# A change to a kernel

A Trainium2 kernel in raw Bass. Each change is traced through the code before it is run; then its result is given, and at the end why.

## The inputs

From the reference program:

~~~python
D_MODEL = 2048
BATCH = 1
SEQ = 256
DEPTH = 1
CHUNK = 64
D_PLE = 256
FOX_HEAD_DIM = 64
FOX_WIDTH = D_MODEL // 2
FOX_HEADS = FOX_WIDTH // FOX_HEAD_DIM
Q_BLOCK = 128
SSD_HEAD_DIM = 64
SSD_WIDTH = D_MODEL // 2
SSD_HEADS = SSD_WIDTH // SSD_HEAD_DIM
SSD_GROUPS = 2
SSD_STATE = 128
SSD_CONV = 4
SSD_CONV_DIM = SSD_WIDTH + 2 * SSD_GROUPS * SSD_STATE
MIX_WIDTH = FOX_WIDTH + SSD_WIDTH
IN_SPLITS = [
    FOX_WIDTH,
    FOX_WIDTH,
    FOX_WIDTH,
    FOX_HEADS,
    SSD_WIDTH,
    SSD_GROUPS * SSD_STATE,
    SSD_GROUPS * SSD_STATE,
    SSD_WIDTH,
    SSD_HEADS,
]
IN_COLS = int(sum(IN_SPLITS))
D_FF = 5632
FFN_CONV = 3
EPS = 1e-6
kernel_name = "hybrid_fox_ssd_convffn_ple"
_drawn_inputs = setup_inputs
def setup_inputs(seed: int = 0) -> dict:
    key = jax.random.key(seed)
    ks = jax.random.split(key, 24)
    f32 = jnp.float32
    def nrm(k, shape, scale):
        return jax.random.normal(k, shape, f32) * scale
    def gain(k, shape):
        return 1.0 + 0.05 * jax.random.normal(k, shape, f32)
    dt0 = jnp.exp(jax.random.uniform(ks[8], (DEPTH, SSD_HEADS), f32,
                                     np.log(1e-3).astype(np.float32), np.log(1e-1).astype(np.float32)))
    dt_bias = dt0 + jnp.log(-jnp.expm1(-dt0))
    return {
        "x": jax.random.normal(ks[0], (BATCH, SEQ, D_MODEL), f32),
        "p": jax.random.normal(ks[1], (DEPTH, BATCH, SEQ, D_PLE), f32),
        "mix_norm_w": gain(ks[2], (DEPTH, D_MODEL)),
        "w_in": nrm(ks[3], (DEPTH, D_MODEL, IN_COLS), D_MODEL ** -0.5),
        "fox_forget_bias": jax.random.uniform(ks[4], (DEPTH, FOX_HEADS), f32, 1.0, 4.0),
        "ssd_conv_w": nrm(ks[5], (DEPTH, SSD_CONV, SSD_CONV_DIM), SSD_CONV ** -0.5),
        "ssd_conv_b": nrm(ks[6], (DEPTH, SSD_CONV_DIM), 0.02),
        "ssd_dt_bias": dt_bias,
        "ssd_A_log": jnp.log(jax.random.uniform(ks[7], (DEPTH, SSD_HEADS), f32, 1.0, 16.0)),
        "ssd_D": gain(ks[9], (DEPTH, SSD_HEADS)),
        "ssd_norm_w": gain(ks[10], (DEPTH, SSD_WIDTH)),
        "w_out": nrm(ks[11], (DEPTH, MIX_WIDTH, D_MODEL), MIX_WIDTH ** -0.5),
        "ffn_norm_w": gain(ks[12], (DEPTH, D_MODEL)),
        "w_gate_up": nrm(ks[13], (DEPTH, D_MODEL, 2 * D_FF), D_MODEL ** -0.5),
        "ffn_conv_w": nrm(ks[14], (DEPTH, FFN_CONV, D_FF), FFN_CONV ** -0.5),
        "ffn_conv_b": nrm(ks[15], (DEPTH, D_FF), 0.02),
        "w_down": nrm(ks[16], (DEPTH, D_FF, D_MODEL), D_FF ** -0.5),
        "ple_norm_w": gain(ks[17], (DEPTH, D_MODEL)),
        "w_ple_gate": nrm(ks[18], (DEPTH, D_MODEL, D_MODEL), D_MODEL ** -0.5),
        "w_ple_proj": nrm(ks[19], (DEPTH, D_PLE, D_MODEL), D_PLE ** -0.5),
        "final_norm_w": gain(ks[20], (D_MODEL,)),
    }
def setup_inputs(seed=0):
    import zlib
    import numpy as np
    out = dict(_drawn_inputs(seed))
    spreads = {}
    factors = {'ssd_conv_b': 3.428, 'ffn_conv_b': 6.964, 'ple_norm_w': 8.0}
    for name, (base, spread) in spreads.items():
        noise = np.random.default_rng([zlib.crc32(name.encode()), seed]).standard_normal(out[name].shape)
        drawn = base * np.exp(spread * noise) if base else spread * noise
        out[name] = __import__('jax').numpy.asarray(drawn.astype(out[name].dtype))
    for name, factor in factors.items():
        out[name] = (out[name] * factor).astype(out[name].dtype)
    return out
~~~

## The kernel

This version passes the check below. Parts that the changes do not touch are left out, as marked.

~~~python
from contextlib import ExitStack
import concourse.bass as bass
from concourse import mybir
F32 = mybir.dt.float32
F32R = mybir.dt.float32r
BF16 = mybir.dt.bfloat16
ALU = mybir.AluOpType
ACT = mybir.ActivationFunctionType
AX_X = mybir.AxisListType.X
P = 128
EPS = 1e-6
MASKED = -1e30
RING = 4
CHUNK = 1024
COLS = 512
# ... lines 16 to 20 left out
def build(nc, x, p, mix_norm_w, w_in, fox_forget_bias, ssd_conv_w, ssd_conv_b, ssd_dt_bias, ssd_A_log,
          ssd_D, ssd_norm_w, w_out, ffn_norm_w, w_gate_up, ffn_conv_w, ffn_conv_b, w_down, ple_norm_w,
          w_ple_gate, w_ple_proj, final_norm_w, out):
    _, T, D = x.shape
    TT = T // P
# ... lines 26 to 29 left out
    HD = W // H
# ... lines 31 to 37 left out
    KC = ssd_conv_w.shape[1]
# ... lines 39 to 41 left out
    KU = KD // 2
# ... lines 43 to 50 left out
    class Group:
        def __init__(self, name, view, col, operand, banks, chunks, by_token=False, cols=COLS):
            self.name, self.view, self.col, self.operand = name, view, col, operand
            self.banks, self.chunks, self.by_token, self.cols = banks, chunks, by_token, cols
            self.wide = cols < COLS
    SET_A, SET_B, SET_C, SET_D = (2, 3), (4, 5), (0, 1), (6, 7)
    KP = KD // 2
# ... lines 58 to 60 left out
    for n, c in in_cols:
        banks = lambda: (SET_A, SET_B)[len(in_groups) % 2]
        if n == "q0" or n[0] == "v":
            in_groups.append(Group(n, win_v, c, "h", banks(), KP, n[0] == "v"))
        else:
            for i in range(2):
                in_groups.append(Group(n + "ab"[i], win_v, c + i * HALF, "h", banks(), KP // 2, cols=HALF))
    wide_names = [g.name for g in in_groups if g.wide]
    assert in_groups[-1].banks == SET_A
    OUT_SETS, DOWN_SETS = (SET_B, SET_A, SET_C, SET_D), (SET_C, SET_A, SET_B, SET_D)
    out_groups = [Group(f"o{i}", wout_v, COLS * i, "mix", b, KP, by_token=True) for i, b in enumerate(OUT_SETS)]
    halves = [(g, 0, KP // 2) for g in range(3)] + [(g, KP // 2, KP) for g in range(3)] + [(3, 0, KP)]
    front = [(g, c) for g in in_groups for c in range(g.chunks)]
    front += [(out_groups[g], c) for g, a, b in halves for c in range(a, b)]
    n_ffn = len(front)
    n_down = n_ffn + NU * KU
    KDN = FT // 2
# ... lines 78 to 83 stand in the diff
        pg = Group(f"pg{i}", wpg_v, COLS * i, "h", GATE_BANKS[i % 2], KP, by_token=True)
        tail += [(pg, c) for c in range(KP)]
        tail.insert(-(KP - PROJ_AT), (Group(f"pp{i}", wpp_v, COLS * i, "p", PROJ_BANKS, 1, by_token=True), 0))
    n_last = n_ple + (NDN - 1) * (KP + 1)
    assert n_ffn % RING == 0 and n_down % RING == 0 and n_ple % RING == 0 and NU % 2 == 0 and KU % RING == 0 and KDN % RING == 2
    X_PIECES = [(0, 1), (1, 2)] + [(a, a + 2) for a in range(2, KD // 2, 2)]
    def last_of(steps, base):
        return {g.name: base + i for i, (g, c) in enumerate(steps)}
    done = last_of(front, 0) | last_of(tail, n_ple)
    ctx = ExitStack()
    with ctx:
        def sb(name, shape, dt=F32):
            return ctx.enter_context(nc.sbuf_tensor(name, shape, dt))
        def sem(name):
            return ctx.enter_context(nc.semaphore(name))
        xtok = sb("xtok", [P, TT, D])
# ... lines 100 to 109 left out
        rms_col = sb("rms_col", [P, TT])
# ... lines 111 to 115 left out
        eps = sb("eps", [P, 1])
        arena = (nc.sbuf_base + 63) // 64 * 64
        top = [0]
        def at(name, shape, dt=F32, offset=None):
            size = 4 if dt != BF16 else 2
            for n in shape[1:]:
                size *= n
            offset = top[0] if offset is None else offset
            top[0] = max(top[0], (offset + size + 31) // 32 * 32)
            assert arena + top[0] <= nc.sbuf_usable_end, (name, arena + top[0], nc.sbuf_usable_end)
            return nc.alloc_sbuf_tensor_at(name, shape, dt, offset=arena + offset)
        K1 = 1024
# ... lines 128 to 166 left out
        for place in (40 * K1, 8 * FT * T):
            turn_blocks.append(at(f"turn_blocks{len(turn_blocks)}", [P, TT, COLS], offset=place))
            turned_cols.append(at(f"turned_cols{len(turned_cols)}", [P, TT * NB, MT, BLK], offset=place + 4 * K1))
        turn_dram = nc.dram_tensor("turn_dram", [TT, P, COLS], F32)
        x_squares = at("x_squares", [P, D], offset=0)
        ptok = at("ptok", [P, TT, DP], offset=56 * K1)
        par_rows = at("par_rows", [P, 3, P], offset=58 * K1)
        mix_rows = at("mix_rows", [KD, P], offset=60 * K1)
        scan_keep, cum = at("scan_keep", [2 * H, T], offset=64 * K1), at("cum", [2 * H, T], offset=65 * K1)
        fd_raw = at("fd_raw", [4 * H, T], offset=66 * K1)
        fdt = at("fdt", [P, 6, TT, 2 * H], offset=70 * K1)
        bias_tok, a_tok = (at(n, [P, 2 * H], offset=70 * K1 + (12 + i) * 8 * H) for i, n in enumerate(("bias_tok", "a_tok")))
        idle_in = at("idle_in", [P, COLS], BF16, offset=72 * K1)
        mixHi, mixLo = at("mixHi", [P, KD, T], F32R, 0), at("mixLo", [P, KD, T], F32R, 16 * K1)
# ... lines 181 to 184 left out
        gate_out = at("gate_out", [P, 2, T])
        silu_g = at("silu_g", [P, 2, T])
        unit_spare = at("unit_spare", [P, COLS])
        flat = lambda t: t[:, :, :].rearrange("p a t -> p (a t)")
        unit_tok, unit_blocks = (flat(sumsq), flat(sq)), (flat(rms), unit_spare[:, :])
        unit_dram = nc.dram_tensor("unit_dram", [TT, P, COLS], F32)
        gate_x = at("gate_x", [P, TT, COLS], offset=16 * K1)
# ... lines 192 to 202 stand in the diff
        o = 2 * KD
        par_ssdn, o = par[:, 0, o:o + WT], o + WT
        par_cb, o = par[:, 0, o:o + CT], o + CT
        par_fb = par[:, 0, o:o + FT]
        par_spans = (o + FT, KC * CT + FT, 2 * FT)
        assert max(par_spans) <= P
        par_cw = [par[:, 1, i * CT:(i + 1) * CT] for i in range(KC)]
        par_fw = [par[:, 1, KC * CT:KC * CT + FT], par[:, 2, 0:FT], par[:, 2, FT:2 * FT]]
        w_landed = [sem(f"w_landed{s}") for s in range(RING)]
        w_hi_made, w_lo_made, w_used = sem("w_hi_made"), sem("w_lo_made"), sem("w_used")
        first_landed, first_hi_made, first_lo_made = map(sem, ("first_landed", "first_hi_made", "first_lo_made"))
        gain_landed, gain_turned, gain_copied = sem("gain_landed"), sem("gain_turned"), sem("gain_copied")
        par_landed, p_landed = sem("par_landed"), sem("p_landed")
        tables_loaded, idle_in_made = sem("tables_loaded"), sem("idle_in_made")
        x_landed = [sem(f"x_landed{j}") for j in range(len(X_PIECES))]
        fd_landed, small_landed, alog_landed = sem("fd_landed"), sem("small_landed"), sem("alog_landed")
        pool_step, consts_made, masks_made = sem("pool_step"), sem("consts_made"), sem("masks_made")
        par_turned, par_copied, p_turned, p_hi_made, p_lo_made = map(
            sem, ("par_turned", "par_copied", "p_turned", "p_hi_made", "p_lo_made"))
        x_turned, x_new = sem("x_turned"), sem("x_new")
        blocks_made, blocks_out, cols_landed = sem("blocks_made"), sem("blocks_out"), sem("cols_landed")
        h_hi_made, h_lo_made = sem("h_hi_made"), sem("h_lo_made")
        x_squared, x_summed, root_made, rms_col_made, rms_spread, rms_made = map(
            sem, ("x_squared", "x_summed", "root_made", "rms_col_made", "rms_spread", "rms_made"))
        dve_evac = sem("dve_evac")
        part_made, part_added, qk_scaled, qk_landed, conv_first = map(
            sem, ("part_made", "part_added", "qk_scaled", "qk_landed", "conv_first"))
        conv_step, silu_made = sem("conv_step"), sem("silu_made")
        xs_turned, xdt_made, xdt_hi_made, xdt_lo_made = map(sem, ("xs_turned", "xdt_made", "xdt_hi_made", "xdt_lo_made"))
        cb_ready, cb_copied = sem("cb_ready"), sem("cb_copied")
        wfd_hi_made, wfd_lo_made, fd_ready, fd_step, fd_abs, fd_exp, a_exp = map(
            sem, ("wfd_hi_made", "wfd_lo_made", "fd_ready", "fd_step", "fd_abs", "fd_exp", "a_exp"))
        fd_copied, fd_turned, falls_made, falls_turned, cum_made, cum_turned = map(
            sem, ("fd_copied", "fd_turned", "falls_made", "falls_turned", "cum_made", "cum_turned"))
        fox_rows_made, dt_copied = sem("fox_rows_made"), sem("dt_copied")
        d_paired = sem("d_paired")
        ssd_rows_made, ssd_rows_out, falls_bounded = sem("ssd_rows_made"), sem("ssd_rows_out"), sem("falls_bounded")
        q_filled, fox_rows_out, fox_rows_landed = sem("q_filled"), sem("fox_rows_out"), sem("fox_rows_landed")
        spread_landed = [sem(f"spread_landed{s}") for s in range(ROWS_AHEAD)]
        v_hi_made, v_lo_made = sem("v_hi_made"), sem("v_lo_made")
        s_ready, max_made, prob_made, inv_made, prob_normed, prob_turned, prob_hi_made, prob_lo_made = map(
            sem, ("s_ready", "max_made", "prob_made", "inv_made", "prob_normed", "prob_turned", "prob_hi_made", "prob_lo_made"))
        o_ready, y_part_made, y_made = map(sem, ("o_ready", "y_part_made", "y_made"))
        decay_made, m_made, m_hi_made, m_lo_made, yo_ready, yo_part_made, y_summed, ys_made = map(
            sem, ("decay_made", "m_made", "m_hi_made", "m_lo_made", "yo_ready", "yo_part_made", "y_summed", "ys_made"))
        z_scaled, z_made, gated, y_squared, y_sums_made, y_root_made, y_rms_made, y_normed = map(
            sem, ("z_scaled", "z_made", "gated", "y_squared", "y_sums_made", "y_root_made", "y_rms_made", "y_normed"))
        mix_hi_made, mix_lo_made = sem("mix_hi_made"), sem("mix_lo_made")
        ffn_step, ffn_silu, ffn_act, ffn_hi, gate_out_free = map(
            sem, ("ffn_step", "ffn_silu", "ffn_act", "ffn_hi", "gate_out_free"))
        unit_left, unit_turned, unit_out, unit_landed = map(
            sem, ("unit_left", "unit_turned", "unit_out", "unit_landed"))
        gain_fin_landed, stored = sem("gain_fin_landed"), sem("stored")
# ... lines 256 to 261 stand in the diff
            if n >= RING:
                sp.wait_ge(w_lo_made, n + RING * q - RING + 1)
            sp.dma_start(w_raw[:, n % RING, :].rearrange("p (a c) -> p a c", a=src.shape[1]), src).then_inc(w_landed[n % RING], 16)
        def load_unit_chunk(sp, n, src, q=0):
            if n >= RING:
                sp.wait_ge(w_lo_made, n + RING * q - RING + 1)
            for a in range(2):
# ... lines 269 to 274 left out
        def parts(n):
            if n_last <= n < n_last + KP - 1:
                return last_hi[:, n - n_last, :], last_lo[:, n - n_last, :]
            return w_hi[:, n % RING, :], w_lo[:, n % RING, :]
        def make_hi(act, n, q=0):
            act.wait_ge(*landed(n, q))
            if RING <= n < n_last:
                act.wait_ge(w_used, n + RING * q - RING + 1)
            elif n >= n_last + KP - 1:
                act.wait_ge(w_used, n_last)
            act.activation(parts(n)[0], w_raw[:, n % RING, :], ACT.Copy).then_inc(w_hi_made, 1)
        def make_lo(dve, n, q=0):
            dve.wait_ge(w_hi_made, n + RING * q + 1)
            hi, lo = parts(n)
            dve.tensor_tensor(lo, w_raw[:, n % RING, :], hi, ALU.subtract).then_inc(w_lo_made, 1)
# ... lines 290 to 292 left out
        def multiply_by_pass(pe, n, tiles, bank_of, hi_made, lo_made, turn=None):
            def one_pass(parts_, part):
                for i, k, m, start, stop in tiles:
                    dst = ps[:, bank_of[m // 2], (m % 2) * T:(m % 2) * T + T]
                    mm = pe.matmul(dst, parts_[:, n % RING, i * P:(i + 1) * P], h_parts[:, k, part, :],
# ... lines 298 to 310 left out
        def multiply_wide(pe, n, both_of, bank_of, first, last, q=0):
            pe.wait_ge(w_lo_made, n + RING * q + 1)
            tiles = CHUNK // P
            for i in range(tiles):
                k, m = divmod(i, len(bank_of))
                both = both_of(k)
                hi, lo = (w[:, n % RING, i * P:(i + 1) * P] for w in (w_hi, w_lo))
                pe.matmul(ps[:, bank_of[m], T:2 * T], lo, both[:, 0, :],
                          start=first and k == 0, stop=False, skip_group_check=True)
                mm = pe.matmul(ps[:, bank_of[m], :], hi, both.rearrange("p b t -> p (b t)"),
                               start=False, stop=last and k == tiles // len(bank_of) - 1, skip_group_check=True)
            return mm.then_inc(w_used, 1)
        def pair_tiles(first, last):
            return [(kk, m, first and kk == 0, last and kk == 1) for kk in range(2) for m in range(MT)]
        UNIT_BANKS = (SET_C, SET_A)
# ... lines 326 to 350 left out
        def carry_back(sp, norm, i):
            n = carried_before(norm, i)
            sp.wait_ge(blocks_out, 16 * (n + 1))
            if i > 0:
                sp.wait_ge(h_lo_made, norm * KD + MT * i)
            by_quarter = turn_dram.rearrange("t (i k) (j c) -> j k (t i) c", k=BLK, j=NB)
            for j in range(NB):
# ... lines 358 to 364 stand in the diff
                return multiply_wide(pe, n, lambda k: h_parts[:, 4 * c + k, :, :], g.banks, first, last)
            pe.wait_ge(w_lo_made, n + 1)
            order = [(kk, t) for t in range(TT) for kk in range(2)] if last else [(kk, t) for kk in range(2) for t in range(TT)]
# ... lines 368 to 383 stand in the diff
        evacuated |= {f"o{i}": (x_new, TT * (i + 1)) for i in range(NDN)}
        evacuated |= {f"dn{i}": (x_new, TT * (NDN + i + 1)) for i in range(NDN)}
        part_freed = {n: (conv_step, CONV_STEPS * i + 1) for i, n in enumerate(n for n in wide_names if n[0] in "bx")}
        qk_names = [n for n in wide_names if n[0] in "qk"]
        part_freed |= {n: (qk_landed, 32 * (i + 1)) for i, n in enumerate(qk_names)}
        part_freed |= {n: (z_scaled, i + 1) for i, n in enumerate(n for n in wide_names if n[0] == "z")}
        def part_of(g):
# ... lines 391 to 395 left out
        def wait_banks(pe, name, banks):
            waits = {}
            for b in banks:
# ... lines 399 to 401 left out
                bank_user[b] = evacuated[name]
# ... lines 403 to 413 left out
        def plan():
# ... lines 415 to 454 left out
            a0 = end["v0"]
# ... lines 456 to 484 left out
        GROUP = KP + 1
# ... lines 486 to 494 left out
        TURN_BANK, SPARE_BANK = 6, 7
        X_BANKS = (0, 1, 6, 7)
        XS_BANKS = (0, 1, 6, 7)
# ... lines 498 to 500 left out
        def _(sp):
            as_rows = lambda a: a.rearrange("(r p) -> r p", p=P)
            x_v = x[0].rearrange("(t p) n -> p t n", p=P)
            for j, (a, b) in enumerate(X_PIECES):
                cols = slice(2 * a * P, 2 * b * P)
# ... lines 506 to 556 left out
            for g in range(NDN):
                n0 = n_down + g * KDN
                cols = slice(g * COLS, (g + 1) * COLS)
                peeled = 14
                for c in range(peeled):
# ... lines 562 to 567 left out
                    elif c == CARRY_OUT:
                        carry_out(sp, 2, g - 1)
                    elif c == CARRY_BACK:
                        carry_back(sp, 2, g - 1)
                    load_chunk(sp, n0 + c, wdn_v[:, 2 * c:2 * c + 2, cols])
                with sp.Fori(0, (KDN - peeled) // RING) as q:
                    for j in range(RING):
                        load_chunk(sp, n0 + peeled + j, wdn_v[:, bass.ds(q * (2 * RING) + 2 * (peeled + j), 2), cols], q)
            for i, (g, c) in enumerate(tail):
                if i == LAST_OUT:
                    carry_out(sp, 2, NDN - 1)
                if i == LAST_BACK:
                    carry_back(sp, 2, NDN - 1)
                load_chunk(sp, n_ple + i, chunk_of(g, c))
# ... lines 582 to 593 stand in the diff
            steps = [0]
            def link(ins):
                steps[0] += 1
                ins.then_inc(pool_step, 1)
            def linked():
                pool.wait_ge(pool_step, steps[0])
            def select(dst, src, keep, fill, base, per_partition, per_column, n):
                return pool.affine_select(out=dst, in_=src, compare_op=keep, fill=fill, base=base,
# ... lines 602 to 608 left out
            pool.memset(eps[:, :], EPS).then_inc(consts_made, 1)
# ... lines 610 to 678 left out
        def _(pe):
# ... lines 680 to 687 left out
            def turn_x(b):
# ... lines 689 to 693 left out
                for kk in range(2):
                    for t in range(TT):
                        k = 2 * b + kk
                        mm = pe.transpose(ps[:, X_BANKS[b % len(X_BANKS)], kk * T + t * P:kk * T + t * P + P],
# ... lines 698 to 715 left out
            def turn_par():
                pe.wait_ge(par_landed, 16 * 12)
                pe.wait_ge(h_lo_made, KD)
                for i, r in enumerate(par_spans):
                    mm = pe.transpose(ps[:, 1, i * P:i * P + r], par_rows[0:r, i, :], ident[0:r, 0:r])
                mm.then_inc(par_turned, 1)
            def turn_p():
                pe.wait_ge(p_landed, 16)
                pe.wait_ge(h_lo_made, KD)
                for kk in range(2):
                    for t in range(TT):
                        mm = pe.transpose(ps[:, 0, kk * T + t * P:kk * T + t * P + P],
                                          ptok[:, t, kk * P:(kk + 1) * P], ident[:, :])
                mm.then_inc(p_turned, 1)
            def spread_rms(norm, bank):
                pe.wait_ge(rms_col_made, norm + 1)
                for t in range(TT):
                    mm = pe.matmul(ps[:, bank, t * P:(t + 1) * P], rms_col[:, t:t + 1].to_broadcast([P, P]), ident[:, :],
# ... lines 734 to 775 left out
            def fox(i):
                if 2 <= i < H + 2:
# ... lines 778 to 781 left out
                    for b in range(3):
                        mm = pe.transpose(ps[:, TURN_BANK, b * P:(b + 1) * P], prob[:, h % 2, b * P:(b + 1) * P], ident[:, :])
                    mm.then_inc(prob_turned, 1)
                if i >= 3:
# ... lines 786 to 791 left out
                    for n, (probs, width, t) in enumerate(VALUE_ORDER):
                        a, b, dst = ((0, T, 0), (T, 3 * P, P))[t]
                        mm = pe.matmul(ps[0:width, s_bank(h + 1), dst:T], v_parts[:, t, h, 0:width], probs[:, h % 2, a:b],
# ... lines 795 to 814 left out
            def ssd(i):
                if i >= 2:
# ... lines 817 to 822 left out
                    for n, (m, width, t) in enumerate(STATE_ORDER):
                        a, b, dst = ((0, T, 0), (T, 3 * P, P))[t]
                        mm = pe.matmul(ps[0:width, s_bank(h), dst:T], xdt_parts[:, t, h, 0:width], m[:, h % 2, a:b],
                                       start=n == 0, stop=n in (1, 3), skip_group_check=True)
                    mm.then_inc(yo_ready, 1)
            def turn_xs(half):
# ... lines 829 to 835 left out
                for t in range(TT):
                    for j in range(WT // 2):
                        mm = pe.transpose(ps[:, XS_BANKS[TT * half + t], j * P:(j + 1) * P],
# ... lines 839 to 863 left out
            def ffn_chunk(n, k, half, q=0):
                pe.wait_ge(w_lo_made, n + RING * q + 1)
                first, last = k == 0, k == KU - 1
                order = [(kk, t) for t in range(TT) for kk in range(2)] if last else [(kk, t) for kk in range(2) for t in range(TT)]
                for kk, t in order:
                    hi, lo = (w[:, n % RING, kk * COLS:(kk + 1) * COLS] for w in (w_hi, w_lo))
                    dst = ps[:, UNIT_BANKS[half][t], :]
# ... lines 871 to 873 left out
                    mm = pe.matmul(dst, b, hi, start=False, stop=last and kk == 1)
                mm.then_inc(w_used, 1)
            for j in range(2):
                for k in range(KU):
                    if j == 0:
                        if k == 0:
                            pe.wait_ge(*evacuated["o2"])
                        pe.wait_ge(h_lo_made, KD + 2 * k + 2)
                    elif k == 0:
                        pe.wait_ge(*evacuated["o1"])
# ... lines 884 to 890 left out
            for g in range(NDN):
                n0 = n_down + g * KDN
                def chunk(j):
                    n = n0 + j
                    first, last = j == 0, j == KDN - 1
                    pe.wait_ge(w_lo_made, n + 1)
                    order = [(kk, t) for t in range(TT) for kk in range(2)] if last else [(kk, t) for kk in range(2) for t in range(TT)]
                    for kk, t in order:
                        a, b = (o_[:, 2 * j + kk, t * P:(t + 1) * P] for o_ in (actHi, actLo))
                        hi, lo = (w[:, n % RING, kk * COLS:(kk + 1) * COLS] for w in (w_hi, w_lo))
                        dst = ps[:, DOWN_SETS[g][t], :]
                        pe.matmul(dst, a, hi, start=first and kk == 0, stop=False)
                        pe.matmul(dst, a, lo, start=False, stop=False)
                        mm = pe.matmul(dst, b, hi, start=False, stop=last and kk == 1)
                    return mm.then_inc(w_used, 1)
# ... lines 906 to 912 left out
            for n, (g, c) in enumerate(tail):
                i = n // GROUP
                if g.name[:2] == "pg" and c == 0:
                    if i < 2:
                        pe.wait_ge(*evacuated[f"dn{i}"])
                    else:
                        pe.wait_ge(ple_sig, TT * (i - 1))
                if g.name[:2] == "pp":
                    if i == 0:
                        pe.wait_ge(*evacuated["dn2"])
                    else:
                        pe.wait_ge(ple_mul, TT * i)
# ... lines 925 to 933 stand in the diff
                return act.activation(dst, src, ACT.Copy, scale=scale)
            def make_h(norm, k, gain):
                if norm > 0:
                    source, landings = carried_x(norm, k)
                    act.wait_ge(cols_landed, landings)
                    copy(by_block(hHi[:, k, :]), source, gain[:, k:k + 1]).then_inc(h_hi_made, 1)
                    return
                source, turn = turned_x(k)
                act.wait_ge(x_turned, turn)
                copy(hHi[:, k, :], source, gain[:, k:k + 1]).then_inc(h_hi_made, 1)
            def square_columns(norm, i):
                for t in range(TT):
# ... lines 946 to 948 left out
                    act.activation(sq[:, :, :], xtok[:, t, i * COLS:(i + 1) * COLS], ACT.Square,
                                   accum_out=x_ssq[:, norm - 1, t, i:i + 1]).then_inc(x_squared, 1)
            def root_x(norm):
                if norm == 0:
                    act.wait_ge(x_squared, TT)
                    act.wait_ge(tables_loaded, 1)
                else:
                    act.wait_ge(x_summed, norm)
                act.activation(root[:, T:T + TT], x_sum[:, norm, :], ACT.Sqrt, bias=eps[:, :], scale=1.0 / D).then_inc(root_made, 1)
            def conv_silu(u):
                act.wait_ge(conv_step, CONV_STEPS * (u + 1))
                dst = bcT[:, 2 * u:2 * u + 2, :] if u < 2 else xsT[:, 2 * (u - 2):2 * (u - 2) + 2, :]
                act.activation(dst, conv_out[:, u % 2, :, :], ACT.Silu).then_inc(silu_made, 1)
            def leave_v(g):
                act.wait_ge(w_used, done[g.name] + 1)
                half = int(g.name[1])
                heads = slice(half * H // 2, (half + 1) * H // 2)
                for t in range(TT):
                    act.activation(v_parts[:, t, heads, 0:HD], ps[:, g.banks[t], :].rearrange("p (h d) -> p h d", d=HD),
                                   ACT.Copy, scale=rms_col[:, t:t + 1]).then_inc(v_hi_made, 1)
# ... lines 969 to 972 left out
            def take_part(g):
                i = wide_names.index(g.name)
                act.wait_ge(w_used, done[g.name] + 1)
# ... lines 976 to 978 left out
            def conv_first_tap(u):
# ... lines 980 to 982 left out
                for e in range(2):
                    ch = conv_channel(u) + e
                    act.activation(conv_out[:, u % 2, e, :], conv_in[:, e, 4:4 + T], ACT.Identity, bias=par_cb[:, ch:ch + 1],
                                   scale=par_cw[KC - 1][:, ch:ch + 1]).then_inc(conv_first, 1)
# ... lines 987 to 1010 left out
            def fox(i):
# ... lines 1012 to 1023 left out
                if i < H:
# ... lines 1025 to 1028 left out
                    for t, (a, b) in enumerate(((0, P), (P, 3 * P))):
                        act.activation(prob[:, h % 2, a:b], prob[:, h % 2, a:b], ACT.Exp, scale=-1.0,
                                       bias=neg_max[:, h, t:t + 1], accum_out=row_sum[:, h, t:t + 1]).then_inc(prob_made, 1)
            def ssd(i):
# ... lines 1033 to 1044 left out
                if i < H:
# ... lines 1046 to 1052 left out
                    for t, (a, b) in enumerate(((0, T), (T, 3 * P))):
                        act.activation(row[:, a:b], row[:, a:b], ACT.Relu, bias=cum_tok[:, t, H + h:H + h + 1],
                                       scale=-1.0).then_inc(falls_bounded, 1)
# ... lines 1056 to 1110 left out
            def ffn_unit_hi(u):
                act.wait_ge(ffn_act, u + 1)
                dst = actHi[:, 2 * u:2 * u + 2, :] if isinstance(u, int) else actHi[:, bass.ds(u * 2, 2), :]
# ... lines 1114 to 1157 left out
            def ple_sigmoid(i, only=(0, 1)):
                for t in only:
                    if t == 0:
                        act.wait_ge(gate_first, i + 1)
                        act.wait_ge(rms_col_made, 3)
                    else:
                        act.wait_ge(w_used, n_ple + GROUP * (i + 1) if i < NDN - 1 else n_last + 1)
                    if i > 0:
                        act.wait_ge(ple_mul, TT * (i - 1) + t + 1)
                    act.activation(pg_sig[:, t, :], ps[:, GATE_BANKS[i % 2][t], :], ACT.Sigmoid,
                                   scale=rms_col[:, t:t + 1]).then_inc(ple_sig, 1)
            def square(i, t):
                act.wait_ge(out_added, TT * i + t + 1)
                if i + t > 0:
                    act.wait_ge(out_squared, TT * i + t)
                act.activation(squares[:, :], xtok[:, t, i * COLS:(i + 1) * COLS], ACT.Square,
                               accum_out=out_ssq[:, t, i:i + 1]).then_inc(out_squared, 1)
            for n in range(len(tail)):
                make_hi(act, n_ple + n)
                if n == LEAD:
                    leave_down(NDN - 1)
                if n == LEAD + 1:
                    root_x(2)
                if n == LAST_H:
                    turn_down(NDN - 1)
                for i in range(NDN - 1):
                    if n == i * GROUP + SIG_AT:
                        ple_sigmoid(i)
# ... lines 1186 to 1205 stand in the diff
                dve.wait_ge(h_hi_made, norm * KD + k // 2 * 2 + 2)
                if norm > 0:
                    dve.scalar_tensor_tensor(by_block(hLo[:, k, :]), carried_x(norm, k)[0], gain[:, k:k + 1], by_block(hHi[:, k, :]),
                                             ALU.mult, ALU.subtract).then_inc(h_lo_made, 1)
                    return
                dve.scalar_tensor_tensor(hLo[:, k, :], turned_x(k)[0], gain[:, k:k + 1], hHi[:, k, :],
                                         ALU.mult, ALU.subtract).then_inc(h_lo_made, 1)
            def add_columns(i, banks):
                for t in range(TT):
                    cols = xtok[:, t, i * COLS:(i + 1) * COLS]
                    dve.tensor_tensor(cols, ps[:, banks[t], :], cols, ALU.add).then_inc(x_new, 1)
            def turn_blocks_of(norm, i):
# ... lines 1218 to 1220 left out
                for t in range(TT):
                    dve.wait_ge(x_new, NDN * TT * (norm - 1) + TT * i + t + 1)
                    dve.transpose(turn_blocks[norm - 1][:, t, :].rearrange("p (j m q) -> p m j q", j=NB, q=BLK),
                                  xtok[:, t, i * COLS:(i + 1) * COLS].rearrange("p (m j k) -> p m j k", j=NB, k=BLK)
                                  ).then_inc(blocks_made, 1)
            def sum_columns(norm):
                dve.wait_ge(x_squared, TT + NDN * TT * norm)
                dve.reduce_sum(x_sum[:, norm, :], x_ssq[:, norm - 1, :, :], AX_X).then_inc(x_summed, 1)
            def invert_root(norm):
                dve.wait_ge(root_made, norm + 1)
                dve.reciprocal(rms_col[:, :], root[:, T:T + TT]).then_inc(rms_col_made, 1)
            def copy_rms(norm, bank):
                dve.wait_ge(rms_spread, norm + 1)
                for j in range(2):
                    ins = dve.tensor_copy(rms[:, j, :], ps[:, bank, 0:T])
                ins.then_inc(rms_made, 1)
                dve.wait_ge(rms_made, norm + 1)
            pair = lambda bank: ps[:, bank, :].rearrange("p (a t) -> p a t", a=2)
            def conv_taps(u, a, b):
                dve.wait_ge(conv_first, 2 * u + 2)
                for back in range(a, b):
                    for e in range(2):
                        dst, src = conv_out[:, u % 2, e, :], conv_in[:, e, 4 - back:4 - back + T]
# ... lines 1244 to 1246 left out
                        dve.scalar_tensor_tensor(dst, src, par_cw[KC - 1 - back][:, ch:ch + 1], dst,
                                                 ALU.mult, ALU.add).then_inc(conv_step, 1)
            def leave_q0():
                dve.wait_ge(w_used, done["q0"] + 1)
                for b in range(2):
                    for e, q in enumerate((qE, qO)):
                        r, k = slice(e * HD, (e + 1) * HD), q_place[e](2 * b)
                        ins = dve.scalar_tensor_tensor(q[r, k:k + 2, :], pair(groups["q0"].banks[b])[r], HD ** -0.5,
                                                       rms[r, :, :], ALU.mult, ALU.mult)
                ins.then_inc(dve_evac, 1)
            def take_part(g):
# ... lines 1258 to 1272 left out
                if g.name[0] == "q":
                    ins = dve.scalar_tensor_tensor(part[:, :, :], part[:, :, :], HD ** -0.5, rms[:, :, :], ALU.mult, ALU.mult)
                elif g.name[0] == "k":
                    ins = dve.tensor_tensor(part[:, :, :], part[:, :, :], rms[:, :, :], ALU.mult)
                else:
                    ins = dve.tensor_tensor(zT[:, k:k + 2, :], part[:, :, :], rms[:, :, :], ALU.mult)
# ... lines 1279 to 1324 left out
            def make_row(attention):
                c = cum[:, :]
                if not attention:
                    by_pair = d_all[:, :].rearrange("p (k e) -> p k e", e=2)
                    for e in range(2):
                        half = slice(e * HD, (e + 1) * HD)
                        ins = dve.tensor_copy(d_pairs[half, :], by_pair[half, :, e])
# ... lines 1332 to 1580 left out
            def gate_projection(i, t):
                dve.wait_ge(ple_sig, TT * i + t + 1)
                if i > 0:
                    dve.wait_ge(out_added, TT * (i - 1) + t + 1)
                dve.tensor_tensor(gate_x[:, t, :], ps[:, PROJ_BANKS[t], :], pg_sig[:, t, :], ALU.mult).then_inc(ple_mul, 1)
            def ple_add(i, t):
                dve.wait_ge(ple_mul, TT * i + t + 1)
                cols = xtok[:, t, i * COLS:(i + 1) * COLS]
                dve.tensor_tensor(cols, cols, gate_x[:, t, :], ALU.add).then_inc(out_added, 1)
            def ple_gain(i, t):
                dve.wait_ge(out_squared, TT * i + t + 1)
                if i + t == 0:
                    dve.wait_ge(gain_fin_landed, 16)
                cols = xtok[:, t, i * COLS:(i + 1) * COLS]
                dve.tensor_tensor(cols, cols, gain_fin[:, i * COLS:(i + 1) * COLS], ALU.mult).then_inc(out_gained, 1)
            for n in range(len(tail)):
                make_lo(dve, n_ple + n)
                if n == LEAD:
                    leave_down(NDN - 1)
                if n == LEAD + 1:
                    sum_columns(2)
                    invert_root(2)
                if n == LAST_H:
                    turn_down(NDN - 1)
                for i in range(NDN - 1):
                    for place, step in ((MUL_AT, gate_projection), (ADD_AT, ple_add), (GAIN_AT, ple_gain)):
# ... lines 1607 to 1629 stand in the diff
def kernel(**inputs):
    import numpy as np
    import concourse.bacc as bacc
    from concourse.bass_utils import run_bass_kernel_spmd
    nc = bacc.Bacc("TRN2", target_bir_lowering=False, num_devices=1)
    arrays, args = {}, []
# ... lines 1636 to 1643 left out
~~~

## The check

Each version is built for the chip and then run in the instruction-level simulator with its race detector on. The run must end, and the outputs must be finite and agree with the reference within bounds. A version can fail by a data race, a semaphore race, a deadlock, NaN or inf, wrong values, a read of memory that it has not written, or a refusal by the build. The simulator fills memory that was never written with NaN and refuses most reads of bytes that still belong to an earlier tile.

## Change 1, to the kernel above

~~~diff
--- before.py
+++ after.py
@@ -78,6 +78,7 @@
     NDN = D // COLS
     n_ple = n_down + NDN * KDN
     PROJ_AT = 6
+    LAST_PIECES = ((0, 0, COLS), (1, 0, COLS // 2), (1, COLS // 2, COLS))
     GATE_BANKS, PROJ_BANKS = (SET_C, SET_A), SET_B
     tail = []
     for i in range(NDN):
@@ -192,11 +193,11 @@
         pg_sig = at("pg_sig", [P, TT, COLS], offset=20 * K1)
         gain_fin = at("gain_fin", [P, D], offset=24 * K1)
         squares = at("squares", [P, COLS], offset=32 * K1)
-        out_ssq = at("out_ssq", [P, TT, NDN], offset=34 * K1)
+        out_ssq = at("out_ssq", [P, TT, NDN + 1], offset=34 * K1)
         last_hi, last_lo = (at(n, [P, KP - 1, CHUNK], F32R, offset=36 * K1 + 4 * CHUNK * (KP - 1) * i)
                             for i, n in enumerate(("last_hi", "last_lo")))
-        out_sum, out_root, out_rms = (at(n, [P, TT], offset=34 * K1 + 128 * (i + 1))
-                                      for i, n in enumerate(("out_sum", "out_root", "out_rms")))
+        out_sum, out_root, out_rms, out_bias = (at(n, [P, TT], offset=34 * K1 + 128 * i)
+                                                for i, n in ((1, "out_sum"), (2, "out_root"), (3, "out_rms"), (5, "out_bias")))
         unread = at("unread", [P, 1], offset=34 * K1 + 512)
         ps = ctx.enter_context(nc.psum_tensor("ps", [P, 8, 512], F32))
         par_ffn, par_ple = (par[:, 0, i * KD:(i + 1) * KD] for i in range(2))
@@ -256,6 +257,7 @@
         gate_first, ple_sig, ple_mul, out_added, out_squared, out_gained = map(
             sem, ("gate_first", "ple_sig", "ple_mul", "out_added", "out_squared", "out_gained"))
         out_sum_made, out_root_made, out_rms_made = map(sem, ("out_sum_made", "out_root_made", "out_rms_made"))
+        half_gated, out_bias_made = sem("half_gated"), sem("out_bias_made")
         out_final, out_final_act = sem("out_final"), sem("out_final_act")
         block = ctx.enter_context(nc.Block())
         def load_chunk(sp, n, src, q=0):
@@ -358,7 +360,7 @@
                 rows_ = slice(j * BLK, (j + 1) * BLK)
                 sp.dma_start(turned_cols[norm - 1][rows_, :, :, :].rearrange("p a m q -> p a (m q)"),
                              by_quarter[j]).then_inc(cols_landed, 16)
-        def multiply_group(pe, n, g, c, only=(0, 1)):
+        def multiply_group(pe, n, g, c, only=(0, 1), a0=0, a1=COLS):
             opHi, opLo = {"h": (hHi, hLo), "mix": (mixHi, mixLo), "p": (pHi, pLo)}[g.operand]
             first, last = c == 0, c == g.chunks - 1
             if g.wide:
@@ -368,16 +370,18 @@
             for i, (kk, t) in enumerate(order):
                 if t not in only:
                     continue
-                hi, lo = (w[:, kk * COLS:(kk + 1) * COLS] for w in parts(n))
-                dst = ps[:, g.banks[t], :]
+                hi, lo = (w[:, kk * COLS + a0:kk * COLS + a1] for w in parts(n))
+                dst = ps[:, (g.banks if a0 == 0 else SET_D)[t], a0:a1]
                 a, b = (o_[:, 2 * c + kk, t * P:(t + 1) * P] for o_ in (opHi, opLo))
                 pe.matmul(dst, a, hi, start=first and kk == 0, stop=False)
                 pe.matmul(dst, a, lo, start=False, stop=False)
                 mm = pe.matmul(dst, b, hi, start=False, stop=last and kk == 1)
                 if g.name[:2] == "pg" and last and i == 1:
                     mm.then_inc(gate_first, 1)
-            if n < n_last or (last and only == (1,)):
+            if n < n_last or (last and only == (1,) and a1 == COLS):
                 mm.then_inc(w_used, 1)
+            elif last and only == (1,):
+                mm.then_inc(half_gated, 1)
         evacuated = {"q0": (dve_evac, 1)} | {n: (part_added, i + 1) for i, n in enumerate(wide_names)}
         evacuated |= {f"v{i}": (v_lo_made, TT * (i + 1)) for i in range(2)}
         NORM = KD // 2
@@ -582,12 +586,17 @@
                 if i == RING:
                     sp.dma_start(gain_fin[:, :], final_norm_w.rearrange("(a n) -> a n", a=1).to_broadcast([P, D])).then_inc(gain_fin_landed, 16)
             out_v = out[0].rearrange("(t p) n -> p t n", p=P)
-            for t in range(TT):
-                for i in range(NDN // 2):
-                    for finished, j in ((out_final, NDN // 2 + i), (out_final_act, i)):
-                        sp.wait_ge(finished, t * (NDN // 2) + i + 1)
-                        cols = slice(j * COLS, (j + 1) * COLS)
-                        sp.dma_start(out_v[:, t, cols], xtok[:, t, cols]).then_inc(stored, 16)
+            def store(finished, count, t, a, b):
+                sp.wait_ge(finished, count)
+                sp.dma_start(out_v[:, t, a:b], xtok[:, t, a:b]).then_inc(stored, 16)
+            last = (NDN - 1) * COLS
+            store(out_final, 1, 0, D // 2, last)
+            store(out_final_act, 1, 0, 0, COLS)
+            store(out_final, 2, 0, last, D)
+            store(out_final_act, 2, 0, COLS, D // 2)
+            store(out_final_act, 3, 1, 0, COLS)
+            store(out_final, 3, 1, D // 2, last + COLS // 2)
+            store(out_final, 4, 1, last + COLS // 2, D)
             sp.wait_ge(stored, 16 * TT * NDN)
         @block.gpsimd
         def _(pool):
@@ -925,9 +934,11 @@
                 if g.name == "pg0":
                     pe.wait_ge(h_lo_made, 2 * KD + 2 * c + 2)
                 multiply_group(pe, n_ple + n, g, c, (0, 1) if i < NDN - 1 or g.name[:2] == "pp" else (0,))
-            for n, (g, c) in enumerate(tail):
-                if n >= len(tail) - GROUP and g.name[:2] == "pg":
-                    multiply_group(pe, n_ple + n, g, c, (1,))
+            pe.wait_ge(*evacuated[f"dn{NDN - 1}"])
+            for t, a, b in LAST_PIECES[1:]:
+                for n, (g, c) in enumerate(tail):
+                    if n >= len(tail) - GROUP and g.name[:2] == "pg":
+                        multiply_group(pe, n_ple + n, g, c, (t,), a, b)
         @block.scalar
         def _(act):
             def copy(dst, src, scale=1.0):
@@ -1186,20 +1197,49 @@
                     if n == i * GROUP + SQUARE_AT:
                         for t in range(TT):
                             square(i, t)
-            for t in range(TT):
-                ple_sigmoid(NDN - 1, (t,))
+            def last_sigmoid(j):
+                t, a, b = LAST_PIECES[j]
+                act.wait_ge(*((gate_first, NDN), (half_gated, 1), (w_used, n_last + 1))[j])
+                act.wait_ge(ple_mul, TT * (NDN - 2) + t + 1)
+                act.activation(pg_sig[:, t, a:b], ps[:, (GATE_BANKS[(NDN - 1) % 2] if a == 0 else SET_D)[t], a:b], ACT.Sigmoid,
+                               scale=rms_col[:, t:t + 1]).then_inc(ple_sig, 1)
+            def last_square(j):
+                t, a, b = LAST_PIECES[j]
+                act.wait_ge(out_added, TT * (NDN - 1) + j + 1)
+                act.wait_ge(out_squared, TT * (NDN - 1) + j)
+                act.activation(squares[:, a:b], xtok[:, t, D - COLS + a:D - COLS + b], ACT.Square,
+                               accum_out=out_ssq[:, t, NDN - 1:NDN]).then_inc(out_squared, 1)
+            def load_root(t):
                 act.activation(out_root[:, t:t + 1], eps[:, :], ACT.Sqrt).then_inc(tables_loaded, 1)
-                square(NDN - 1, t)
-                act.wait_ge(out_sum_made, t + 1)
-                act.wait_ge(tables_loaded, 2 + 2 * t)
-                act.activation(out_root[:, t:t + 1], out_sum[:, t:t + 1], ACT.Sqrt, bias=eps[:, :], scale=1.0 / D).then_inc(out_root_made, 1)
-                act.wait_ge(out_gained, TT * (NDN - 1))
-                act.wait_ge(out_rms_made, t + 1)
-                for i in range(NDN // 2):
-                    piece = xtok[:, t, i * COLS:(i + 1) * COLS]
-                    copy(piece, piece, out_rms[:, t:t + 1]).then_inc(out_final_act, 1)
-                if t == 0:
-                    act.activation(unread[:, :], eps[:, :], ACT.Sigmoid).then_inc(tables_loaded, 1)
+            def scale_piece(t, i):
+                piece = xtok[:, t, i * COLS:(i + 1) * COLS]
+                copy(piece, piece, out_rms[:, t:t + 1]).then_inc(out_final_act, 1)
+            last_sigmoid(0)
+            load_root(0)
+            last_square(0)
+            act.wait_ge(out_sum_made, 1)
+            act.wait_ge(tables_loaded, 2)
+            act.activation(out_root[:, 0:1], out_sum[:, 0:1], ACT.Sqrt, bias=eps[:, :], scale=1.0 / D).then_inc(out_root_made, 1)
+            act.wait_ge(out_gained, TT * (NDN - 1))
+            act.wait_ge(out_rms_made, 1)
+            for i in range(NDN // 2):
+                scale_piece(0, i)
+            act.activation(unread[:, :], eps[:, :], ACT.Sigmoid).then_inc(tables_loaded, 1)
+            last_sigmoid(1)
+            last_square(1)
+            last_sigmoid(2)
+            load_root(1)
+            act.wait_ge(out_bias_made, 1)
+            act.wait_ge(tables_loaded, 4)
+            act.wait_ge(out_squared, TT * (NDN - 1) + 3)
+            act.activation(out_root[:, 1:2], out_ssq[:, 1, NDN:NDN + 1], ACT.Sqrt, bias=out_bias[:, 1:2],
+                           scale=1.0 / D).then_inc(out_root_made, 1)
+            act.wait_ge(out_rms_made, 2)
+            for i in range(NDN // 2):
+                scale_piece(1, i)
+            act.wait_ge(out_final_act, 4)
+            act.dma_start(out[0].rearrange("(t p) n -> p t n", p=P)[:, 1, COLS:D // 2],
+                          xtok[:, 1, COLS:D // 2]).then_inc(stored, 16)
         @block.vector
         def _(dve):
             def make_h(norm, k, gain):
@@ -1607,23 +1647,50 @@
                         if n == i * GROUP + place:
                             for t in range(TT):
                                 step(i, t)
-            for t in range(TT):
-                gate_projection(NDN - 1, t)
-                ple_add(NDN - 1, t)
-                dve.wait_ge(out_gained, TT * (NDN - 1))
-                dve.wait_ge(out_squared, TT * (NDN - 1) + t + 1)
-                dve.reduce_sum(out_sum[:, t:t + 1], out_ssq[:, t, :], AX_X).then_inc(out_sum_made, 1)
+            last = D - COLS
+            def last_added(j):
+                t, a, b = LAST_PIECES[j]
+                dve.wait_ge(ple_sig, TT * (NDN - 1) + j + 1)
+                dve.wait_ge(out_added, TT * (NDN - 2) + t + 1)
+                dve.tensor_tensor(gate_x[:, t, a:b], ps[:, PROJ_BANKS[t], a:b], pg_sig[:, t, a:b], ALU.mult).then_inc(ple_mul, 1)
+                dve.wait_ge(ple_mul, TT * (NDN - 1) + j + 1)
+                cols = xtok[:, t, last + a:last + b]
+                dve.tensor_tensor(cols, cols, gate_x[:, t, a:b], ALU.add).then_inc(out_added, 1)
+            def invert_out(t):
                 dve.wait_ge(out_root_made, t + 1)
                 dve.reciprocal(out_rms[:, t:t + 1], out_root[:, t:t + 1]).then_inc(out_rms_made, 1)
                 dve.wait_ge(out_rms_made, t + 1)
-                for i in range(NDN // 2, NDN):
-                    piece = xtok[:, t, i * COLS:(i + 1) * COLS]
-                    if i < NDN - 1:
-                        ins = dve.tensor_scalar(piece, piece, out_rms[:, t:t + 1], None, ALU.mult)
-                    else:
-                        ins = dve.scalar_tensor_tensor(piece, piece, out_rms[:, t:t + 1], gain_fin[:, i * COLS:D],
-                                                       ALU.mult, ALU.mult)
-                    ins.then_inc(out_final, 1)
+            def finish(t, a, b, gain):
+                piece = xtok[:, t, a:b]
+                if not gain:
+                    ins = dve.tensor_scalar(piece, piece, out_rms[:, t:t + 1], None, ALU.mult)
+                else:
+                    ins = dve.scalar_tensor_tensor(piece, piece, out_rms[:, t:t + 1], gain_fin[:, a:b], ALU.mult, ALU.mult)
+                ins.then_inc(out_final, 1)
+            last_added(0)
+            dve.wait_ge(out_gained, TT * (NDN - 1))
+            dve.wait_ge(out_squared, TT * (NDN - 1) + 1)
+            dve.reduce_sum(out_sum[:, 0:1], out_ssq[:, 0, 0:NDN], AX_X).then_inc(out_sum_made, 1)
+            invert_out(0)
+            finish(0, D // 2, last, False)
+            finish(0, last, D, True)
+            t, a, b = LAST_PIECES[1]
+            last_added(1)
+            dve.wait_ge(out_squared, TT * (NDN - 1) + 2)
+            dve.tensor_tensor(xtok[:, t, last + a:last + b], xtok[:, t, last + a:last + b], gain_fin[:, last + a:last + b],
+                              ALU.mult).then_inc(out_gained, 1)
+            dve.reduce_sum(out_sum[:, 1:2], out_ssq[:, 1, 0:NDN], AX_X).then_inc(out_sum_made, 1)
+            dve.wait_ge(out_sum_made, 2)
+            dve.tensor_scalar(out_bias[:, 1:2], out_sum[:, 1:2], 1.0 / D, EPS, ALU.mult, ALU.add).then_inc(out_bias_made, 1)
+            t, a, b = LAST_PIECES[2]
+            last_added(2)
+            dve.wait_ge(out_added, TT * (NDN - 1) + 3)
+            dve.tensor_tensor_reduce(gate_x[:, t, a:b], xtok[:, t, last + a:last + b], xtok[:, t, last + a:last + b], 1.0, 0.0,
+                                     ALU.mult, ALU.add, accum_out=out_ssq[:, t, NDN:NDN + 1]).then_inc(out_squared, 1)
+            invert_out(1)
+            dve.wait_ge(out_gained, TT * (NDN - 1) + 1)
+            finish(1, D // 2, last + a, False)
+            finish(1, last + a, D, True)
 _INS = ["x", "p", "mix_norm_w", "w_in", "fox_forget_bias", "ssd_conv_w", "ssd_conv_b", "ssd_dt_bias", "ssd_A_log",
         "ssd_D", "ssd_norm_w", "w_out", "ffn_norm_w", "w_gate_up", "ffn_conv_w", "ffn_conv_b", "w_down",
         "ple_norm_w", "w_ple_gate", "w_ple_proj", "final_norm_w"]
~~~

### Trace

1. The hunks, in order.
- `LAST_PIECES`: token tile 0 whole, tile 1 in halves 0:256 and 256:512.
- `out_ssq` grows to `NDN + 1` columns; `out_bias` is added at 34K+640.
- New semaphores `half_gated`, `out_bias_made`.
- `multiply_group` takes `a0`, `a1`; the second half goes to `SET_D`; the first half increments `half_gated`.
- SP: seven stores in place of eight.
- PE: a wait on `evacuated["dn3"]`, then two passes over pg3 for t=1.
- ACT: tail unrolled, with one store issued from the ACT queue.
- DVE: tail unrolled, with `out_bias` and a `tensor_tensor_reduce`.

2. Constants. D=2048, COLS=512, NDN=4, TT=2, KD=16, KP=8, GROUP=9. pg3 uses `GATE_BANKS[1]` = SET_A = (2,3); `PROJ_BANKS` = (4,5); SET_D = (6,7). Before the last group `ple_sig`, `ple_mul`, `out_added`, `out_squared`, `out_gained` each total 6.

3. Layout from 34K. `out_ssq` takes 2·5·4 = 40 bytes, below `out_sum` at +128. `out_root` +256, `out_rms` +384, `unread` +512..516, `out_bias` +640..648, `last_hi` at 36K = +2048. All are disjoint.

4. PE banks. Half one writes bank 3, columns 0:256; half two writes bank 7, columns 256:512. The Trainium skill, PSUM — Partial Sum Buffer, says two engines collide on a bank and quadrant even at disjoint columns. ACT reads bank 3 after `half_gated` while PE writes bank 7, so those differ. Is bank 7 free? dn3 used `DOWN_SETS[3]` = SET_D; the new wait is `x_new >= 2·(4+3+1)` = 16, the last `add_columns` read of bank 7. Other users of banks 6 and 7 in `leave_down` and `turn_down` are left out; the printed `make_h` for norm > 0 reads `carried_x`, not PSUM. Each half opens with `start=first and kk == 0` in its own bank.

5. `w_used`. In the last group the order puts pp3 at place 8−(8−6) = 6, so the steps are n_last+0..5 pg, +6 pp, +7, +8 pg. None has n < n_last. The only increment is `last and only == (1,) and a1 == COLS`, on half two: the total is n_last+1, which `last_sigmoid(2)` waits for. `half_gated`: pp3 has last true but only=(0,1), no increment; pg3 with (0,) none; half one gives 1. `gate_first`: on the last chunk i == 1 is (kk=1, t=0), skipped in both t=1 passes, so the total stays 4. No matmul carries two new increments. The weight parts of the last group are not rewritten by any later `make_hi`, so a third read is safe.

6. `ple_sig`: ACT alone increments, j=0,1,2 giving 7, 8, 9; `last_added` waits 7, 8, 9. Overwriting `pg_sig[:, t]` waits `ple_mul >= 4+t+1` = 5, 6, 6, the group 2 readers. Piece 2 writes columns 256:512 while DVE may read 0:256 of tile 1: disjoint bytes. `gate_x` rewrites wait `out_added` 5, 6, 6; `ple_mul` self-waits are 7, 8, 9.

7. `out_squared` now has two incrementers. ACT gives 7 (`last_square(0)`) and 8 (`last_square(1)`); DVE gives one more. Could DVE's increment meet the wait for 8? DVE itself waits `out_squared >= 8` before reaching the reduce, so its increment can only be the ninth. ACT's wait for 9 then needs that one. `last_square(1)` waits for 7 and `out_added >= 8`; `squares[:, 0:256]` is rewritten only after count 7. The counts are unambiguous.

8. Sum for t=0. `out_ssq[:, 0, 0:4]`: columns 0..2 from group squares, column 3 at count 7; the slice `0:NDN` avoids the unwritten `[0, 4]`. The root, reciprocal and scaling follow `out_sum_made` 1, `out_root_made` 1, `out_rms_made` 1. `finish(0, last, D, True)` follows the square's read at count 7.

9. Sum for t=1. `[1, 3]` holds the sum over columns 1536:1792, written at count 8, before the gain multiply that waits for 8. `out_bias` = out_sum/D + EPS, after `out_sum_made >= 2`. `[1, 4]` holds the sum over 1792:2048. The root is sqrt(ssq4/D + out_bias), the full mean square plus EPS. `finish(1, 1024, 1792, False)` covers group 2 columns (gained, count 6) and 1536:1792 (gained, count 7, waited for). `finish(1, 1792, 2048, True)` applies the gain once. It overwrites what the reduce read; `invert_out(1)` waits on the root, which waited on count 9. The reduce writes `gate_x[:, 1, 256:512]` after `out_added >= 9`, the add that read it.

10. The new instruction. `tensor_tensor_reduce` has two SBUF inputs from partition 0, same quadrant, fp32 throughout. Its builder is not printed, so the argument order (1.0 and 0.0, mult and add) and whether the increment covers the accumulator write cannot be checked; the Trainium skill, VectorE: DVE Perf Modes, treats the accumulator read as a second instruction. Taken as scale 1.0 and seed 0.0 it gives the sum of squares.

11. `tables_loaded`. One earlier, `load_root(0)` 2, the `unread` sigmoid 3, `load_root(1)` 4; the waits for 2 and 4 order the two writes of each `out_root` column. `out_root[:, 1:2]` has no earlier reader.

12. Deadlock? ACT: sigmoid 1, square 1 (needs `out_added` 8, which needs `ple_sig` 8, already issued), sigmoid 2, then `out_bias_made`, which DVE gives after count 8 and before `last_added(2)`. DVE's `last_added(2)` needs `ple_sig` 9, issued before ACT's waits. PE's wait for `x_new` 16 depends on `leave_down(3)` at n == LEAD, early in the tail. No cycle forms.

13. Stores. `out_final` 1..4: t0 1024:1536, t0 1536:2048, t1 1024:1792, t1 1792:2048, matching the four SP stores. `out_final_act` 1..3: t0 0:512, t0 512:1024, t1 0:512; count 4 gates ACT's own store of t1 512:1024. ACT may issue plain DMAs, per the Trainium skill, DMA: Bandwidth & Descriptors. Coverage of both tiles is complete without overlap. Eight DMAs give 128 = 16·2·4. Two queues now increment `stored`, but the single wait is for the full total, which needs every increment; partial counts are never waited on. `scale_piece(1, i)` follows `out_gained >= 6`, waited earlier on ACT, and each gain followed its square.

14. PSUM reads of bank 5: DVE alone reads both halves; pp3 finished before pg3's later matmuls, which complete in program order, and `ple_sig` follows them. Before half one overwrites bank 3, pg1's reads ended under `ple_sig >= 4`, waited at pg3's first chunk.

15. Weighing. No printed line shows a missing order, a wrong count or a wrong sum. The riskiest new access is ACT's read of `out_ssq[:, 1, 4:5]`, closed by `act.wait_ge(out_squared, TT * (NDN - 1) + 3)`; next is PE's write to bank 7, closed by the wait on `evacuated["dn3"]`. The remaining doubt lies in the unseen builder of `tensor_tensor_reduce`. The version is expected to pass.

Verdict before the run: it passes the check (chance of passing: 72 in 100).

### Result

The version passed the check. It also gave the right result on a Trainium2 chip.

## Why change 1 passed

A near version failed with a data race:

~~~text
PsumBankConflict: PSUM bank conflict (core 0): Activation READ(ps) and the earlier PE WRITE(ps) both use PSUM bank 3, partitions 0-31, and nothing orders them: the earlier instruction is PE instruction #5731 and engine Activation is only synchronized with PE instructions through #5711.
Prior Instruction I-5910 :  PE Matmult out=[dt.float32@ps_set+1792:[[4096, 128], [1, 256]]] in=[dt.float32r@last_lo_112_set+3328:[[7168, 128], [1, 256]], dt.float32r@h_parts_set+3200:[[8192, 128], [1, 128]]] start_tensor_calc=False stop_tensor_calc=False tile_size=(128, 128) tile_position=(0, 0) 
[cut]
~~~

From that version to this one:

~~~diff
--- before.py
+++ after.py
@@ -372,5 +372,5 @@
                     continue
                 hi, lo = (w[:, kk * COLS + a0:kk * COLS + a1] for w in parts(n))
-                dst = ps[:, g.banks[t], a0:a1]
+                dst = ps[:, (g.banks if a0 == 0 else SET_D)[t], a0:a1]
                 a, b = (o_[:, 2 * c + kk, t * P:(t + 1) * P] for o_ in (opHi, opLo))
                 pe.matmul(dst, a, hi, start=first and kk == 0, stop=False)
@@ -935,4 +935,5 @@
                     pe.wait_ge(h_lo_made, 2 * KD + 2 * c + 2)
                 multiply_group(pe, n_ple + n, g, c, (0, 1) if i < NDN - 1 or g.name[:2] == "pp" else (0,))
+            pe.wait_ge(*evacuated[f"dn{NDN - 1}"])
             for t, a, b in LAST_PIECES[1:]:
                 for n, (g, c) in enumerate(tail):
@@ -1201,5 +1202,5 @@
                 act.wait_ge(*((gate_first, NDN), (half_gated, 1), (w_used, n_last + 1))[j])
                 act.wait_ge(ple_mul, TT * (NDN - 2) + t + 1)
-                act.activation(pg_sig[:, t, a:b], ps[:, GATE_BANKS[(NDN - 1) % 2][t], a:b], ACT.Sigmoid,
+                act.activation(pg_sig[:, t, a:b], ps[:, (GATE_BANKS[(NDN - 1) % 2] if a == 0 else SET_D)[t], a:b], ACT.Sigmoid,
                                scale=rms_col[:, t:t + 1]).then_inc(ple_sig, 1)
             def last_square(j):
~~~

The weakest place is the split of pg3's tile 1 into two column halves. `last_sigmoid(1)` reads the first half, `ps[:, 3, 0:256]`, after `half_gated`, its only wait on PE (its other wait, `ple_mul`, is on DVE), and PE goes straight on to the second half.

The deciding rule comes from the Trainium skill, PSUM — Partial Sum Buffer: two engines on one bank and quadrant collide even at disjoint columns. The message applies the same rule.

In the near version `dst = ps[:, g.banks[t], a0:a1]` put both halves in bank 3. I-5910 writes `ps_set+1792`, which is 3·512+256, 256 wide: the second half. ACT was synchronized with PE only through #5711 and the write is #5731. The message is cut, but the reader is likely `last_sigmoid(1)`.

This version writes `dst = ps[:, (g.banks if a0 == 0 else SET_D)[t], a0:a1]`, so the second half lands in bank 7 and the sigmoid's index follows it. Bank 7 last held dn3's tile 1; `pe.wait_ge(*evacuated[f"dn{NDN - 1}"])`, `x_new >= 16`, frees it. A version with the bank move but without that wait: not run. The read of bank 7 waits for `w_used >= n_last + 1`, incremented by the final matmul. The right result on a chip comes from the chip run.

The trace in hindsight. Step 4 decided it: first half in bank 3, second in bank 7, closed by the bank rule and `x_new >= 16`.

Step 4 rested on left-out lines for other users of banks 6 and 7 (`leave_down`, `turn_down`). Step 10 guessed the arguments of `tensor_tensor_reduce`. Step 12 took LEAD, not printed, as early. The pass settles all three: no conflict on bank 7, no deadlock, and the reduce gives the sum of squares with its increment accepted by the race detector. Step 15 ranked the read of `out_ssq[:, 1, 4:5]` first; the near version's run shows the bank choice was the risk that actually broke.

To carry over. When a matmul output is split by columns so that ScalarE or VectorE reads the first part while TensorE still writes the second, check that the parts lie in different PSUM banks. Check also that a wait frees the newly used bank from its last reader.
